# A change to a kernel

A Trainium2 kernel in Tile. Each change is traced through the code before it is run; then its result is given, and at the end why.

## The inputs

From the reference program:

~~~python
D_MODEL = 1024
BATCH = 1
SEQ = 256
DEPTH = 1
A_HEADS = 8
A_HEAD_DIM = 128
IDX_HEADS = 8
IDX_DIM = 64
TOPK_MAX = 256
Q_BLOCK = 128
REL_BUCKETS = 32
REL_MAX_DIST = 128
B_HEADS = 8
B_HEAD_DIM = D_MODEL // B_HEADS
B_CHUNK = 64
C_HEADS = 4
C_QK_DIM = 256
C_V_DIM = 512
C_CHUNK = 128
N_GROUPS = 4
EXPERTS_PER_GROUP = 8
N_EXPERTS = N_GROUPS * EXPERTS_PER_GROUP
EXPERT_TOPK = 2
D_EXPERT = 512
EPS = 1e-6
A_WIDTH = A_HEADS * A_HEAD_DIM
B_WIDTH = B_HEADS * B_HEAD_DIM
C_QK_WIDTH = C_HEADS * C_QK_DIM
C_V_WIDTH = C_HEADS * C_V_DIM
IN_SPLITS = (A_WIDTH, A_WIDTH, A_WIDTH, IDX_HEADS * IDX_DIM, IDX_DIM, IDX_HEADS,
             B_WIDTH, B_WIDTH, B_WIDTH, B_WIDTH,
             C_QK_WIDTH, C_QK_WIDTH, C_V_WIDTH, C_V_WIDTH,
             D_MODEL, D_MODEL, D_MODEL)
N_IN = sum(IN_SPLITS)
DEPTH_2 = 2
N_A = DEPTH_2 // 2
N_B = DEPTH_2 - N_A
D_FF = ((8 * D_MODEL // 3 + 127) // 128) * 128
FFN_RES_SCALE = 0.5
D_A = 2 * D_MODEL
CHUNK = 128
SGU_GROUPS = 8
def setup_inputs(seed=0):
    out = dict(first_inputs(seed))
    for name, value in second_inputs(seed + 1).items():
        if name != "x":
            out[name + "_2"] = value
    return out
def setup_inputs(seed=0):
    import zlib
    import numpy as np
    out = dict(_drawn_inputs(seed))
    spreads = {}
    factors = {'norm2_g': 2.765,
     'hgrn_norm_g': 4.145,
     'router_group_b': 64.0,
     'router_expert_b': 8.0,
     'ffn_norm_2': 3.866,
     'mix_norm_2': 3.916,
     'a_ln_g_2': 33.074,
     'a_ln_b_2': 32.238,
     'a_b_s_2': 4.81,
     'kv_norm_2': 20.349,
     'final_norm_2': 8.328}
    for name, (base, spread) in spreads.items():
        noise = np.random.default_rng([zlib.crc32(name.encode()), seed]).standard_normal(out[name].shape)
        drawn = base * np.exp(spread * noise) if base else spread * noise
        out[name] = jnp.asarray(drawn.astype(out[name].dtype))
    for name, factor in factors.items():
        out[name] = (out[name] * factor).astype(out[name].dtype)
    return out
~~~

## The kernel

This version passes the check below. Parts that the changes do not touch are left out, as marked.

~~~python
import numpy as np
from contextlib import ExitStack, contextmanager
import concourse.bass as bass
import concourse.tile as tile
from concourse import mybir
from concourse.bass import ds
F32 = mybir.dt.float32
F32R = mybir.dt.float32r
I32 = mybir.dt.int32
U8 = mybir.dt.uint8
AF = mybir.ActivationFunctionType
OP = mybir.AluOpType
# ... lines 13 to 16 left out
S = 256
KT = D // 128
NEG = -1.0e38
REPL = -3.4e38
EPS = 1e-6
NE = 32
DE = 512
CAP = 64
DFF = 2816
NF = DFF // 128
AH = 8
BH = 8
# ... lines 29 to 35 stand in the diff
TCK = dict(schedule_with_timeline_sim=True)
def pack_b(w):
    k, n = w.shape
    return w.reshape(k // 128, 128, n // 256, 256).transpose(2, 1, 0, 3).reshape(n // 256, 128, -1)
def pack_a(w):
    k, n = w.shape
    return w.reshape(k // 512, 4, 128, n // 512, 512).transpose(3, 0, 2, 1, 4).reshape(-1, 128, 2048)
def pack_o(w):
    k = w.shape[0]
    return w.reshape(k // 256, 2, 128, 1024).transpose(0, 2, 1, 3).reshape(k // 256, 128, 2048)
def col(v):
    return v.reshape(-1, 128).T
def constants():
    p = np.arange(128)
    out = {}
    ident = np.eye(128, dtype=np.float32)
    out["ident"] = ident
    out["anti"] = np.ascontiguousarray(ident[::-1])
# ... lines 54 to 57 left out
    for i in range(7):
        c = 1 << i
        m = (s // (2 * c) == t // (2 * c)) & ((s // c) % 2 == 0)
        lev.append(m[:, (p // c) % 2 == 1])
# ... lines 62 to 75 left out
    oh = np.zeros((128, 384), np.float32)
    oh[bucket, np.arange(384)] = 1.0
    out["bucket"] = oh
    sel = np.zeros((128, 136), np.float32)
    sel[:64, :64] = sel[:64, 64:128] = np.eye(64)
    sel[64:72, 128:] = np.eye(8)
    out["sel"] = sel
    out["before"] = (s < t).astype(np.float32)
    out["upto"] = (s <= t).astype(np.float32)
    out["iota"] = np.broadcast_to(np.arange(128, dtype=np.float32), (128, 128)).copy()
# ... lines 86 to 88 left out
CONST_1 = ["cneg", "sel", "dec", "cos", "sin", "bucket"]
CONST_0 = ["ident", "anti"]
CONST_M = ["before", "i2", "iota"]
# ... lines 92 to 95 left out
def pack(inp):
# ... lines 97 to 99 left out
    a["k0"] = cat_consts(CONST_0, cs)
# ... lines 101 to 104 left out
    a["ks"] = cat_consts(CONST_S, cs)
# ... lines 106 to 133 left out
    eg = g("expert_w_gate")[0].reshape(NE, 2, 4, 128, 512).transpose(0, 1, 3, 2, 4).reshape(NE, 2, 128, 2048)
    eu = g("expert_w_up")[0].reshape(NE, 2, 4, 128, 512).transpose(0, 1, 3, 2, 4).reshape(NE, 2, 128, 2048)
    ed = g("expert_w_down")[0].reshape(NE, 4, 128, 2, 512).transpose(0, 3, 2, 1, 4).reshape(NE, 2, 128, 2048)
# ... lines 137 to 154 left out
class Program:
    def __init__(self, tc, d, out, dbg=None, cap_limit=CAP):
# ... lines 157 to 164 left out
        self.ahead = []
# ... lines 166 to 181 left out
    def stage(self, ap, n=2048):
        if self.ahead:
            return self.ahead.pop(0)
        ws = self.stg.tile([128, 2048], F32, name="ws", bufs=WS)
# ... lines 186 to 188 left out
        return self.stg.tile(shape, dt, name="whd", bufs=1) if last else self.stg.tile(shape, dt, name="whl", bufs=WHL - 1)
    def load_ahead(self, aps):
        self.ahead = [self.stage(ap) for ap in aps]
# ... lines 192 to 195 left out
    def load_split(self, ap, kt, n=2048):
        nc = self.nc
        ws = self.stage(ap, n)
# ... lines 199 to 203 left out
        parts = []
# ... lines 205 to 235 left out
    def unit_b(self, ap, hi, lo, kt=KT, n=2, mid=None):
        w = self.weights(ap, kt)
        ps = self.psum.tile([128, n, S], F32, name="mm", tag="mm", bufs=4)
        for j in range(n):
            for k in range(kt):
                ins = self.mm3(ps[:, j], *w(k, j * 128, j * 128 + 128), hi[:, k], lo[:, k], k == 0, k == kt - 1)
# ... lines 242 to 246 left out
    def mms(self, n=1, tag="mm"):
        ps = [self.psum.tile([128, 512], F32, name=tag, tag=tag, bufs=4) for _ in range(n)]
        return ps if n > 1 else ps[0]
    def block_a(self, aps, hi, lo, mid=None, between=None):
        ps = self.mms(2)
        last = 4 * len(aps) - 1
# ... lines 253 to 266 left out
    def unit_o(self, acc, ap, pairs, first, last, mid=None):
        w = self.weights(ap, 2)
        if last:
            order = [(k, t, h) for t in range(2) for h in range(2) for k in range(2)]
        else:
            order = [(k, t, h) for k in range(2) for t in range(2) for h in range(2)]
        def mms(k, t, h):
            ts = slice(t * 128, t * 128 + 128)
            return self.mm3(acc[t][h], pairs[k][0][:, ts], pairs[k][1][:, ts], *w(k, h * 512, h * 512 + 512), first and k == 0, last and k == 1)
# ... lines 276 to 283 left out
    def evac(self, out, src, scale=None):
        self.flip ^= 1
        if self.flip:
            if scale is None:
                self.nc.scalar.copy(out, src)
            else:
                self.nc.scalar.activation(out, src, AF.Copy, scale=scale)
        else:
            if scale is None:
                self.nc.vector.tensor_copy(out, src)
            else:
                self.nc.vector.tensor_scalar(out, src, scale, None, op0=OP.mult)
    def rms(self, junk, name="rs"):
        nc = self.nc
        ss = self.small.tile([128, 2], F32, name="ss", bufs=2)
        rs = self.small.tile([128, 2], F32, name=name, bufs=2)
        for t in range(2):
            ins = nc.scalar.activation(junk, self.x[:, t], AF.Square, accum_out=ss[:, t:t + 1])
            if self.edge:
                self.chain(self.edge[1], ins)
        self.edge = None
# ... lines 305 to 307 left out
    def rms_twice(self, junk, gain):
        nc, small = self.nc, self.small
        ss = small.tile([128, 2, 2], F32, name="ss2")
        rs = small.tile([128, 2, 2], F32, name="rs2")
        out = small.tile([128, 2], F32, name="rs13")
        for i in range(2):
            for t in range(2):
                ins = nc.scalar.activation(junk, self.x[:, t], AF.Square, accum_out=ss[:, i, t:t + 1])
                if i == 0:
                    self.chain(self.edge[1], ins)
                    nc.vector.tensor_mul(self.x[:, t], self.x[:, t], gain)
        self.edge = None
# ... lines 320 to 326 left out
        def scale(after):
            for t in range(2):
                self.no_sync(nc.vector.tensor_scalar(self.x[:, t], self.x[:, t], rs[:, 0, t:t + 1], None, op0=OP.mult), after)
            self.dbg("x2", self.x)
        return out, scale
    def xt_split(self, specs, ahead=()):
        nc = self.nc
        def tile_of(t):
            ts = slice(t * 128, t * 128 + 128)
            edge = self.edge
            if edge and t == 0:
                self.fronts, self.nfront = {}, FRONT
                if ahead:
                    self.ready = [self.weights(ap, kt) for ap, kt in ahead]
                    edge[0].append(self.last_split[1])
                    edge[1].append(self.last_split[0])
# ... lines 343 to 345 left out
            pss = self.mms(2)
            for k in range(KT):
                ins = nc.tensor.transpose(pss[k % 2][:, (k // 2) * 128:(k // 2) * 128 + 128],
                                          self.x[:, t, k * 128:k * 128 + 128], self.ident)
            if edge and t == 0:
                if self.rest:
                    self.no_sync(self.rest(), ins)
                self.rest = None
                self.res(1, 0)
            for gain, hi, lo in specs:
                for k in range(KT):
                    if edge and t == 0 and k == 4:
# ... lines 358 to 360 left out
                    h = nc.scalar.activation(hi[:, k, ts], src, AF.Copy, scale=gain[:, k:k + 1])
                    l = nc.vector.scalar_tensor_tensor(lo[:, k, ts], src, gain[:, k:k + 1], hi[:, k, ts].bitcast(F32),
                                                       op0=OP.mult, op1=OP.subtract)
                    if edge:
                        self.chain(edge[0], l)
                        self.chain(edge[1], h)
                        self.fronts[t] = h, l
        return tile_of
    def t_split(self, src, hi, lo, n, gain=None):
        nc = self.nc
        for i in range(0, n, 2):
            ps = self.mms().rearrange("p (a b) -> p a b", a=2)
            for j in range(2):
                for t in range(2):
                    nc.tensor.transpose(ps[:, j, t * 128:t * 128 + 128], src(i + j, t), self.ident)
            c = slice(i, i + 2)
            if gain is None:
                self.split(hi[:, c], lo[:, c], ps)
            else:
                nc.scalar.activation(hi[:, c], ps, AF.Copy, scale=gain)
                nc.vector.scalar_tensor_tensor(lo[:, c], ps, gain, hi[:, c].bitcast(F32), op0=OP.mult, op1=OP.subtract)
    def row(self, pool, ap, n=1024, name="row", **kw):
        r = pool.tile([128, n], F32, name=name, **kw)
        self.nc.sync.dma_start(r, ap.to_broadcast([128, n]))
        return r
    def run(self):
        tc, nc, d = self.tc, self.nc, self.d
        with ExitStack() as es:
            self.main = es.enter_context(tc.tile_pool(name="main", bufs=1))
            self.small = es.enter_context(tc.tile_pool(name="small", bufs=1))
            self.pad(self.small, PADS[0], "pad0")
            self.stg = es.enter_context(tc.tile_pool(name="stg", bufs=3))
            self.psum = es.enter_context(tc.tile_pool(name="psum", bufs=4, space=PSUM))
            self.dram = es.enter_context(tc.tile_pool(name="scr", bufs=1, space=DRAM))
            main = self.main
            self.cm = main.tile([128, KT], F32, name="cm")
            nc.sync.dma_start(self.cm, d["c"])
            self.x = main.tile([128, 2, 1024], F32, name="x")
            for t in range(2):
                nc.sync.dma_start(self.x[:, t], d["x"][t * 128:t * 128 + 128])
            k0 = main.tile([128, 256], F32, name="k0")
            nc.sync.dma_start(k0, d["k0"])
            self.ident, self.anti = k0[:, :128], k0[:, 128:]
            self.ones = main.tile([128, 128], F32, name="ones")
            nc.vector.memset(self.ones, 1.0)
            self.mhalf = main.tile([128, 32], F32, name="mhalf")
# ... lines 407 to 413 stand in the diff
            eights = ExitStack()
            self.exs = eights.enter_context(tc.tile_pool(name="exs", bufs=1))
            self.slots = [self.exs.tile([128, 2048], F32, name="wp")]
            self.units = [(2 * p + j, u) for p in range(NE // 2) for u in range(6) for j in range(2)]
            self.nload = self.nuse = 0
            self.pad(self.exs, PADS[1], "pad1")
            self.b8p = eights.enter_context(tc.tile_pool(name="b8", bufs=1))
            with tc.tile_pool(name="mix", bufs=1) as self.mix:
                self.hybrid()
# ... lines 423 to 429 stand in the diff
            self.dbg("f0", self.x)
            with tc.tile_pool(name="sgu", bufs=1) as self.sgup:
                self.sgu()
            self.dbg("m0", self.x)
            self.ffn(1)
            self.kvp = es.enter_context(tc.tile_pool(name="kv", bufs=1))
            with tc.tile_pool(name="kvt", bufs=1) as kvt:
                self.ffn(2, between=self.kv(kvt))
            self.dbg("f1", self.x)
            with tc.tile_pool(name="sb", bufs=1) as self.sbp:
                self.stick()
            self.dbg("m1", self.x)
# ... lines 442 to 449 stand in the diff
        ss = self.small.tile([128, 2, 2], F32, name="ssl")
        rs = self.small.tile([128, 2], F32, name="rsl")
        order = []
        def finish(t, h):
            o = self.x[:, t, h * 512:h * 512 + 512]
            self.chain(order, nc.vector.scalar_tensor_tensor(o, o, rs[:, t:t + 1], g[:, h * 512:h * 512 + 512], op0=OP.mult, op1=OP.mult))
            nc.sync.dma_start(self.out[t * 128:t * 128 + 128, h * 512:h * 512 + 512], o)
        for t in range(2):
            if t:
                self.rest()
# ... lines 460 to 467 left out
            self.chain(order, nc.vector.scalar_tensor_tensor(b, b, 1.0 / D, a, op0=OP.mult, op1=OP.add))
# ... lines 469 to 471 left out
    def ada_first(self, xt):
        nc = self.nc
        units = {}
        for u in range(4):
            for chunk in (1, 0):
                if u or not chunk:
                    ws = self.b8([128, 2048], name="adaf")
                else:
                    ws = self.mix.tile([128, 2048], F32, name="adw", bufs=1)
                units[u, chunk] = ws
                nc.sync.dma_start(ws, self.d["ada"][chunk * 4 + u])
# ... lines 483 to 488 left out
        def row(u, chunk, n):
            ws, pr = units[u, chunk], self.mms(tag="bg")
            for k in range(n, KT):
                self.chain(pe, nc.tensor.matmul(pr[:1, :256], self.sc[:, k:k + 1], ws[:, k * 256:k * 256 + 256],
# ... lines 493 to 495 left out
        def sums(u, chunk, o, acc=None):
            ps, r = self.mms(tag="bg"), rows.get((u, chunk))
            for j in range(2):
                c = slice(j * 128, j * 128 + 128)
                if acc is not None:
                    self.chain(pe, nc.tensor.matmul(ps[:, j:j + 1], acc[:, c], self.ones[:, 0:1], start=True, stop=r is None))
                if r is not None:
                    self.chain(pe, nc.tensor.matmul(ps[:, j:j + 1], r[:, c], self.ones[:1, 0:1], start=acc is None, stop=True))
            c = slice(2 * u, 2 * u + 2)
            self.chain(dve, nc.vector.tensor_add(o[:, c], ps[:, :2], self.cc[:, 8 + 8 * chunk + 2 * u:10 + 8 * chunk + 2 * u]))
# ... lines 506 to 511 left out
        for u in range(4):
            c = slice(2 * u, 2 * u + 2)
# ... lines 514 to 519 left out
            self.chain(dve, nc.vector.scalar_tensor_tensor(a1[:, c], a1[:, c], 1.0, self.cc[:, c], op0=OP.add, op1=OP.mult))
            hs = []
            for k in (2 * u, 2 * u + 1):
                h = self.small.tile([128, S], F32, name="hn", tag="tmp", bufs=2)
                nc.scalar.activation(h, xt[u][:, k % 2], AF.Identity, bias=sh1[:, k:k + 1], scale=a1[:, k:k + 1])
                nc.scalar.copy(self.hi[:, k], h)
                hs.append(h)
            if u < 3:
                acc = weigh(u + 1)
            for k, h in zip((2 * u, 2 * u + 1), hs):
                self.chain(dve, nc.vector.tensor_sub(self.lo[:, k], h, self.hi[:, k].bitcast(F32)))
    def chain(self, order, ins):
        if order:
            self.no_sync(ins, order[-1])
        order.append(ins)
    def no_sync(self, later, earlier):
        self.tc.add_manual_dep(later.ins, earlier.ins.name,
                               mybir.DependencyInfo(mybir.DependencyClass.NoSync, mybir.DependencyReason.DATA),
                               reason="order")
    def weigh_sum(self, ws, acc, n=KT, order=None):
        for k in range(n):
            w, s = ws[:, k * 256:k * 256 + 256], self.sc[:, k:k + 1]
            if k == 0:
                ins = self.nc.vector.tensor_scalar(acc, w, s, None, op0=OP.mult)
            else:
                ins = self.nc.vector.scalar_tensor_tensor(acc, w, s, acc, op0=OP.mult, op1=OP.add)
            if order is not None:
                self.chain(order, ins)
    def sum_rows(self, acc, o, chunk, u):
        nc = self.nc
        ps = self.mms()
# ... lines 551 to 553 left out
    def ada_jobs(self, chunk, done):
# ... lines 555 to 557 left out
        def step(u):
# ... lines 559 to 563 left out
            ws = self.mix.tile([128, 2048], F32, name="adw", bufs=1)
            nc.sync.dma_start(ws, self.d["ada"][chunk * 4 + u])
            accs[u] = self.small.tile([128, 256], F32, name="acc", bufs=3)
            self.weigh_sum(ws, accs[u])
        return [lambda u=u: step(u) for u in range(5)]
    def ada_row(self, chunk, o):
        nc = self.nc
        ps = self.mms()
# ... lines 572 to 577 left out
    def later_ada(self):
        nc, d = self.nc, self.d
        def scale2(o):
            self.a2c = self.small.tile([128, KT], F32, name="a2c")
# ... lines 582 to 605 left out
    def b8(self, shape, dt=F32, name="b8"):
        return self.b8p.tile(shape, dt, name=name, tag="b8", bufs=NB8)
# ... lines 608 to 610 left out
    def hybrid(self):
        nc, d, mix = self.nc, self.d, self.mix
        hi, lo = self.hi, self.lo
# ... lines 614 to 616 left out
        xn = self.b8([128, 2, 1024], name="xn")
        rs = self.rms(xn[:, 0])
# ... lines 619 to 647 left out
        ps = self.mms()
# ... lines 649 to 651 left out
        ps = self.mms()
        nc.tensor.matmul(ps[:, :S], kk["sel"][:, :128], ikw, start=True, stop=True)
        for t in range(2):
            nc.tensor.matmul(ps[:, S + 8 * t:S + 8 * t + 8], ikw[:, t * 128:t * 128 + 128], kk["sel"][:, 128:], start=True, stop=True)
# ... lines 656 to 658 left out
        sel = [self.select(t, iq, ik, iw) for t in range(2)]
# ... lines 660 to 681 left out
        for _ in self.steps:
# ... lines 683 to 693 left out
        at = self.retention_scores(cqr, ckr)
# ... lines 695 to 715 left out
        s = self.small.tile([128, 512], F32, name="tmp", bufs=2)
# ... lines 717 to 735 left out
        ps = self.psum.tile([128, 512], F32, name="bg", tag="bg", bufs=4)
# ... lines 737 to 741 left out
        self.bias = self.b8([128, AH, S], name="bias")
# ... lines 743 to 802 left out
    def attend(self, pr, av, oa):
        nc, mix = self.nc, self.mix
        for h2 in range(4):
            po = self.mms(tag="bg").rearrange("p (a b) -> p a b", a=2)
            for j in range(2):
# ... lines 808 to 812 left out
                pt = mix.tile([128, 384], F32, name="pt", bufs=2)
# ... lines 814 to 820 left out
    def gated_decay(self, f, q):
# ... lines 822 to 869 left out
        for g in range(2):
            gs = slice(4 * g, 4 * g + 4)
# ... lines 872 to 875 left out
        for i in range(7):
            c = 1 << i
            for g in range(2):
                gs = slice(4 * g, 4 * g + 4)
# ... lines 880 to 884 left out
                nc.vector.tensor_mul(qv[:, :, 1], qv[:, :, 1], tv[:, :, 0:1].to_broadcast([128, nb, c]))
                nc.vector.tensor_mul(kv[:, :, 0], kv[:, :, 0], tv[:, :, 1:2].to_broadcast([128, nb, c]))
# ... lines 887 to 896 left out
    def decay_out(self, att, bi, ob):
        nc, mix = self.nc, self.mix
        att0, att1 = att
        out = (self.b8([128, BH, S], F32R, name="obh"), self.b8([128, BH, S], F32R, name="obl"))
        ms = self.small.tile([128, 16], F32, name="msb")
        rs = self.small.tile([128, 16], F32, name="rsb")
        pss = []
        for t in range(2):
            for g in range(2):
                ps = self.psum.tile([128, 4, 128], F32, name="bg", tag="bg", bufs=4)
                pss.append(ps)
                for j in range(4):
                    h = 4 * g + j
                    hc = slice(h * 128, h * 128 + 128)
# ... lines 911 to 921 left out
        for t in range(2):
            for g in range(2):
                for j in range(4):
                    h = 4 * g + j
                    hc = slice(h * 128, h * 128 + 128)
# ... lines 927 to 929 left out
        self.t_split(lambda c, t: ob[:, t, c * 128:c * 128 + 128], out[0], out[1], BH, gain=self.cc[:, 128:129])
# ... lines 931 to 933 left out
    def rotate(self, a):
        nc = self.nc
        cos = self.kk["cos"][:, None, :].to_broadcast([128, CH, S])
        sin = self.kk["sin"][:, None, :].to_broadcast([128, CH, S])
        e, o = a[:, :, 0], a[:, :, 1]
        tmp = self.b8([128, 2, CH, S], name="rot")
        nc.vector.tensor_mul(tmp[:, 0], o, sin)
        nc.vector.tensor_mul(tmp[:, 1], e, sin)
        nc.vector.tensor_mul(e, e, cos)
        nc.vector.tensor_sub(e, e, tmp[:, 0])
        nc.vector.tensor_mul(o, o, cos)
        nc.vector.tensor_add(o, o, tmp[:, 1])
        return a
    def retention_scores(self, q, k):
        nc = self.nc
        dec = self.kk["dec"].rearrange("p (h t) -> p h t", h=CH)
        at = self.b8([128, CH, 384], name="attc")
        for h in range(CH):
# ... lines 952 to 956 left out
            nc.vector.tensor_mul(at[:, h, :256], ps[:, :256], dec[:, h])
            nc.vector.tensor_mul(at[:, h, 256:], ps[:, 256:], dec[:, h, :128])
        return at
    def retention(self, at, v, oc):
        nc = self.nc
        out = [(self.b8([128, 8, S], F32R, name="och"), self.b8([128, 8, S], F32R, name="ocl")) for _ in range(2)]
        for t in range(2):
# ... lines 964 to 966 left out
            for h in range(CH):
                hc = slice(h * 512, h * 512 + 512)
                ps = self.psum.tile([128, 512], F32, name="bg", tag="bg", bufs=4)
                pss.append(ps)
                if t == 0:
                    nc.tensor.matmul(ps, at[:, h, :128], v[0][:, hc], start=True, stop=True)
                else:
                    nc.tensor.matmul(ps, at[:, h, 128:256], v[0][:, hc], start=True, stop=False)
                    nc.tensor.matmul(ps, at[:, h, 256:], v[1][:, hc], start=False, stop=True)
# ... lines 976 to 978 left out
            nc.gpsimd.tensor_tensor(out=rs, in0=ms, in1=self.mhalf[:, :CH], op=OP.pow)
            for h in range(CH):
                hc = slice(h * 512, h * 512 + 512)
                nc.vector.scalar_tensor_tensor(oc[t][:, hc], pss[h], rs[:, h:h + 1], oc[t][:, hc], op0=OP.mult, op1=OP.mult)
        for z in range(2):
            self.t_split(lambda c, t: oc[t][:, (8 * z + c) * 128:(8 * z + c) * 128 + 128], out[z][0], out[z][1], 8)
        self.dbg("och0", out[0][0].bitcast(F32))
        self.dbg("och1", out[1][0].bitcast(F32))
        return Cat(out[0][0], out[1][0]), Cat(out[0][1], out[1][1])
    def experts(self):
# ... lines 989 to 999 stand in the diff
            rank, topi, gates = self.route(km)
# ... lines 1001 to 1032 stand in the diff
            self.residual(yp, self.gt2)
    def load_slot(self):
        if self.nload < len(self.units):
# ... lines 1036 to 1060 stand in the diff
        if pend is not None:
# ... lines 1062 to 1076 stand in the diff
            V.tensor_copy(gs[j * 64:j * 64 + 64], po[j * 64:j * 64 + 64, 256 + j:257 + j])
        nc.scalar.copy(ot, po[:, :S])
        ahead()
# ... lines 1080 to 1096 stand in the diff
        before, iota = km[:, :128], km[:, 192:320]
        while self.nload < NSLOT:
            self.load_slot()
        def sm(n, name):
            return small.tile([128, 2, n], F32, name=name)
        ones = self.exs.tile([128, 128], F32R, name="ones_r")
        nc.gpsimd.tensor_copy(ones, self.ones)
        earlier = self.exs.tile([128, 128], F32R, name="before_r")
        nc.gpsimd.tensor_copy(earlier, before)
        pm, two = small.tile([128, 4], F32, name="pm"), sm(8, "two")
        nc.gpsimd.tensor_scalar(pm, iota[:, :4], -100.0, None, op0=OP.add)
        nc.gpsimd.memset(two, -NEG)
# ... lines 1109 to 1114 stand in the diff
        def turn(t, q):
            for k in range(4 * q, 4 * q + 4):
                ins = nc.tensor.transpose(pss[t][q][:, (k % 4) * 128:(k % 4) * 128 + 128], self.x[:, t, k * 128:k * 128 + 128], self.ident)
            return ins
        def evac(t, q):
            c = xT[:, t, 4 * q:4 * q + 4].rearrange("p a b -> p (a b)")
            if q and t:
                self.chain(edge[0], V.tensor_copy(c, pss[t][q]))
            else:
                self.chain(edge[1], nc.scalar.copy(c, pss[t][q]))
        def square(t, h):
            self.chain(edge[1], nc.scalar.activation(junk, self.x[:, t, h * 512:h * 512 + 512], AF.Square, accum_out=ss[:, t, h:h + 1]))
        def logits(t):
# ... lines 1128 to 1130 left out
            V.tensor_scalar(ss[:, t, 0:1], ss[:, t, 0:1], 1.0 / D, EPS, op0=OP.mult, op1=OP.add)
            V.scalar_tensor_tensor(ss[:, t, 1:2], ss[:, t, 1:2], 1.0 / D, ss[:, t, 0:1], op0=OP.mult, op1=OP.add)
            ins = nc.gpsimd.tensor_tensor(out=rs[:, t:t + 1], in0=ss[:, t, 1:2], in1=self.mhalf[:, :1], op=OP.pow)
            V.scalar_tensor_tensor(lg[:, t], pl, rs[:, t:t + 1], self.base, op0=OP.mult, op1=OP.add)
            return ins
        turn(0, 0)
        self.no_sync(self.rest(), turn(0, 1))
        self.res(1, 0)
        square(0, 0)
        square(0, 1)
        evac(0, 0)
        evac(0, 1)
        turn(1, 0)
# ... lines 1144 to 1157 stand in the diff
        V.tensor_reduce(gm, lg[:, :, :4], axis=AX.X, op=OP.max)
        V.tensor_tensor(og, lg[:, :, :4], gm.to_broadcast([128, 2, 4]), op=OP.is_equal)
        V.tensor_mul(og, og, pm[:, None].to_broadcast([128, 2, 4]))
        V.tensor_reduce(gi, og, axis=AX.X, op=OP.min)
        V.tensor_tensor(og, pm[:, None].to_broadcast([128, 2, 4]), gi.to_broadcast([128, 2, 4]), op=OP.is_equal)
        og4 = og[:, :, :, None].to_broadcast([128, 2, 4, 8])
        ig, m8, rp, ssel = sm(8, "ig"), sm(8, "m8r"), sm(8, "rp"), sm(8, "ssel")
        ip = small.tile([128, 2, 4, 8], F32, name="ip")
        V.tensor_mul(ip, lg[:, :, 4:].rearrange("p a (g e) -> p a g e", g=4), og4)
        V.tensor_reduce(ig, ip.rearrange("p a g e -> p a e g"), axis=AX.X, op=OP.add)
        for t in range(2):
            V.max(out=m8[:, t], in_=ig[:, t])
        V.tensor_copy(two[:, :, :2], m8[:, :, :2])
        for t in range(2):
# ... lines 1172 to 1178 stand in the diff
        pt = self.mms()[:, :NE]
        for t in range(2):
            nc.tensor.matmul(pt, ones, sel[:, t], start=(t == 0), stop=(t == 1))
        rank = small.tile([128, 2, NE], F32, name="rank")
        V.tensor_scalar(rank, sel.bitcast(F32), -1000.0, 1000.0, op0=OP.mult, op1=OP.add)
        V.tensor_add(rank, rank, pk)
        top = small.tile([128, 1], F32, name="top")
        topi = small.tile([1, 1], I32, name="topi")
        V.tensor_reduce(top, pt, axis=AX.X, op=OP.max)
        V.tensor_copy(topi, top[0:1])
        self.dbg("rank", rank)
        def gates():
            ws, den = sm(8, "wsel"), sm(1, "den")
            gate = small.tile([128, 2, NE], F32, name="gate")
            V.tensor_sub(ge, lg[:, :, :4], gm.to_broadcast([128, 2, 4]))
            nc.scalar.activation(ge, ge, AF.Exp)
            V.tensor_sub(ws, ig, m8[:, :, 0:1].to_broadcast([128, 2, 8]))
            nc.scalar.activation(ws, ws, AF.Exp)
            V.tensor_mul(ws, ws, ssel)
            V.tensor_reduce(den, ws, axis=AX.X, op=OP.add)
            V.tensor_reduce(gs, ge, axis=AX.X, op=OP.add)
            V.tensor_mul(den, den, gs)
            V.reciprocal(den, den)
            V.tensor_mul(ws, ws, den.to_broadcast([128, 2, 8]))
            V.tensor_mul(gate.rearrange("p a (g e) -> p a g e", g=4), og4, ws[:, :, None, :].to_broadcast([128, 2, 4, 8]))
            self.dbg("gate", gate)
            rgs = small.tile([128, NE, 4], F32, name="rgs")
            nc.gpsimd.tensor_copy(rgs[:, :, 0:2], rank.rearrange("p a e -> p e a"))
            nc.gpsimd.tensor_copy(rgs[:, :, 2:4], gate.rearrange("p a e -> p e a"))
            return gate, rgs
        return rank, topi, gates
    def overflow(self, topi, rgs, iota):
        nc, d, tc, exs = self.nc, self.d, self.tc, self.exs
        C = self.cap_limit
        n = nc.values_load(topi[0:1, 0:1], min_val=0, max_val=S)
        rg = self.dram.tile([NE, 128, 4], F32, name="rgscr")
        def mm():
            return self.psum.tile([128, 512], F32, name="mm", tag="mm", bufs=4)
        with tc.If(n > C):
            nc.sync.dma_start(rg.rearrange("e p c -> p e c"), rgs)
            with tc.For_i(0, NE) as e:
                with tc.tile_pool(name="ov", bufs=1) as ov:
# ... lines 1221 to 1226 left out
                    for c0 in range(C, S, 128):
                        oh, ot = [self.exw.tile([128, S], F32, name="ot", bufs=2).rearrange("p (t s) -> p t s", t=2)
                                  for _ in range(2)]
                        rc = ov.tile([128, 2], F32, name="rc")
                        nc.vector.tensor_scalar(rc, r[:, 0:2], float(-c0), None, op0=OP.add)
                        for t in range(2):
                            nc.vector.tensor_scalar(oh[:, t], iota, rc[:, t:t + 1], None, op0=OP.is_equal)
                        ps = mm()
                        for t in range(2):
                            nc.tensor.transpose(ps[:, t * 128:t * 128 + 128], oh[:, t], self.ident)
                        for t in range(2):
                            nc.tensor.matmul(ps[:, 256:257], oh[:, t], r[:, 2 + t:3 + t], start=(t == 0), stop=(t == 1))
                        nc.vector.tensor_copy(ot, ps[:, :256].rearrange("p (t s) -> p t s", t=2))
                        gs = ov.tile([128, 1], F32, name="ogs")
                        nc.vector.tensor_copy(gs, ps[:, 256:257])
# ... lines 1242 to 1254 stand in the diff
                        for ft in range(4):
                            nc.tensor.transpose(ps[:, ft * 128:ft * 128 + 128], s[:, ft * 128:ft * 128 + 128], self.ident)
                        nc.vector.tensor_copy(at, ps)
                        for h in range(2):
                            c = slice(h * 512, h * 512 + 512)
                            ps = mm()
                            for ft in range(4):
                                nc.tensor.matmul(ps, at[:, ft * 128:ft * 128 + 128], weight(4 + h, ft * 512),
                                                 start=(ft == 0), stop=(ft == 3))
                            dn = exs.tile([128, 512], F32, name="odn", tag="act")
                            nc.vector.scalar_tensor_tensor(dn, ps, gs, self.gt2[:, c], op0=OP.mult, op1=OP.mult)
                            for t in range(2):
                                ps = mm()
                                nc.tensor.matmul(ps, ot[:, t], dn, start=True, stop=True)
                                nc.vector.tensor_add(self.x[:, t, c], self.x[:, t, c], ps)
    def ffn(self, i, final=None, between=iter(())):
        nc, d = self.nc, self.d
        n = NF // 2
        with self.tc.tile_pool(name="ffn", bufs=1) as fp:
            gain = self.cc[:, 64 + 8 * i:72 + 8 * i]
            if final is not None:
                both = self.small.tile([128, KT], F32, name="gg")
                nc.vector.tensor_mul(both, gain, self.cc[:, 56:64])
                gain = both
            xt = self.xt_split([(gain, self.hi, self.lo)], [(d["w_fi"][i, z], KT) for z in range(2 if final is None else 1)])
            xt(0)
            if final is not None:
                self.behind, self.nfront = self.fronts[0], FRONT
                self.ready.append(self.load_split(d["w_fi"][i, 1], KT))
                self.behind, self.nfront = None, 0
            pairs = {}
            def pair(u):
                ah = fp.tile([128, 2, S], F32R, name="fh", bufs=3)
                al = fp.tile([128, 2, S], F32R, name="fl", bufs=3)
                pairs[u] = [(ah[:, j], al[:, j]) for j in range(2)]
                return ah, al
            a = fp.tile([128, 2, S], F32, name="fa")
            ps = self.mms(2)
            for z in range(2):
                w = self.weights(d["w_fi"][i, z], KT)
                for t in range(2):
                    ts = slice(t * 128, t * 128 + 128)
                    for k in range(KT):
                        self.mm3(ps[t][:, z * S:z * S + S], self.hi[:, k, ts], self.lo[:, k, ts], *w(k), k == 0, k == KT - 1)
                    if z == t == 0:
                        xt(1)
            junk = fp.tile([128, 1024], F32, name="xn")
            if final is None:
                rs = self.rms(junk)
            else:
                rs, scale = self.rms_twice(junk, final)
            self.rs = rs
            for t in range(2):
                s = fp.tile([128, S], F32, name="fs", bufs=2)
                nc.scalar.activation(s, ps[t][:, :S], AF.Silu, scale=rs[:, t:t + 1])
                ins = nc.vector.scalar_tensor_tensor(a[:, t], ps[t][:, S:], rs[:, t:t + 1], s, op0=OP.mult, op1=OP.mult)
            acc = self.acc4()
            for u in range(1, n):
                g, v = fp.tile([128, 2, S], F32, name="fg", bufs=2), fp.tile([128, 2, S], F32, name="fu", bufs=2)
                pg = self.unit_b(d["w_fi"][i, 2 * u], self.hi, self.lo)
# ... lines 1315 to 1319 left out
                if u == 1 and final is None:
                    self.t_split(lambda c, t: a[:, t, c * 128:c * 128 + 128], *pair(0), 2)
                pv = self.unit_b(d["w_fi"][i, 2 * u + 1], self.hi, self.lo)
                if u == 1 and final is not None:
# ... lines 1324 to 1326 left out
                    self.t_split(lambda c, t: a[:, t, c * 128:c * 128 + 128], *pair(0), 2)
                    scale(ins)
                nc.vector.tensor_mul(v, pv, row)
                nc.vector.tensor_mul(v, v, g)
                self.split(*pair(u), v)
# ... lines 1332 to 1335 left out
    def token_row(self, pool, rs, after):
        nc = self.nc
        dg = pool.tile([128, 2, 128], F32, name="rdiag")
        for t in range(2):
            nc.vector.tensor_scalar(dg[:, t], self.ident, rs[:, t:t + 1], None, op0=OP.mult)
        ps = self.mms()[:, :S]
        self.no_sync(nc.tensor.matmul(ps, self.ones, dg, start=True, stop=True), after)
        row = pool.tile([128, S], F32, name="rrow")
        nc.scalar.copy(row, ps)
        return row[:, None, :].to_broadcast([128, 2, S])
    def residual(self, acc, scale):
        nc = self.nc
        self.edge = [], []
        def res(t, h):
            c = slice(h * 512, h * 512 + 512)
            x = self.x[:, t, c]
            if isinstance(scale, float):
                ins = nc.vector.scalar_tensor_tensor(x, acc[t][h], scale, x, op0=OP.mult, op1=OP.add)
            else:
                tmp = self.small.tile([128, 512], F32, name="tmp", bufs=2)
                self.chain(self.edge[0], nc.vector.tensor_mul(tmp, acc[t][h], scale[:, c]))
                ins = nc.vector.tensor_add(x, x, tmp)
            self.chain(self.edge[0], ins)
        self.res = res
    def sgu(self):
        nc, d, sp, small = self.nc, self.d, self.sgup, self.small
# ... lines 1362 to 1369 left out
        xt = self.xt_split([(self.cc[:, 96:104], self.hi, self.lo)], [(d["w_sv"][z], 4) for z in range(2)])
# ... lines 1371 to 1387 left out
        rs = small.tile([128, 2], F32, name="lnr")
# ... lines 1389 to 1450 left out
        ps = self.block_a([d["w_kv"][0], d["w_kv"][1]], kh, kl)
        kv = kt.tile([128, 2, 2, 512], F32, name="kvx")
        rs = self.rs
# ... lines 1454 to 1471 left out
    def stick(self):
# ... lines 1473 to 1487 left out
        rs = self.rms(sp.tile([128, 1024], F32, name="xn"))
# ... lines 1489 to 1497 left out
        def first():
            before = self.last_mm
            ps = self.mms().rearrange("p (a b) -> p a b", a=2)
            for j in range(2):
                for t in range(2):
                    ins = nc.tensor.transpose(ps[:, j, t * 128:t * 128 + 128], q0[:, t, j * 128:j * 128 + 128], self.ident)
# ... lines 1504 to 1514 left out
                be = sp.tile([128, 4 * S], F32, name="be", bufs=4)
# ... lines 1516 to 1535 left out
        def values(g):
            oh = sp.tile([128, 2, S], F32R, name="oh", bufs=2)
            ol = sp.tile([128, 2, S], F32R, name="ol", bufs=2)
            pts = []
            for j in range(4):
                pt = self.mms()
# ... lines 1542 to 1546 left out
                ptt = sp.tile([128, 384], F32, name="pt", bufs=4)
# ... lines 1548 to 1553 left out
            po = self.mms().rearrange("p (a b) -> p a b", a=2)
            for i in range(2):
                for z in range(2):
                    pt = pts[2 * i + z]
# ... lines 1558 to 1579 left out
def build(arrays, out_ap, nc, dbg=None, **kw):
    aps = {n: nc.dram_tensor("in_" + n, v.shape, mybir.dt.from_np(v.dtype), kind="ExternalInput").ap() for n, v in arrays.items()}
# ... lines 1582 to 1592 left out
~~~

## The check

Each version is built for the chip and then run in the instruction-level simulator with its race detector on. The run must end, and the outputs must be finite and agree with the reference within bounds. A version can fail by a data race, a semaphore race, a deadlock, NaN or inf, wrong values, a read of memory that it has not written, or a refusal by the build. The simulator fills memory that was never written with NaN and refuses most reads of bytes that still belong to an earlier tile. Tile gives a tile its slot at its first write; tiles of one tag take their slots in the order in which the code first writes them, while other ready work may be reordered; a deadlock over slots is found when the kernel is built.

## Change 1, to the kernel above

~~~diff
--- before.py
+++ after.py
@@ -29,7 +29,7 @@
 CH = 4
 NB8 = 9
 WS, WHL, WH2 = 3, 3, 3
-NE_B8, NE_MIX, NSLOT = 8, 4, 19
+NE_B8, NE_MIX, NSLOT = 7, 4, 17
 ADA_EVERY, ADA_FROM = 3, 6
 FRONT = 4
 PADS = 320, 128, 128, 224
@@ -407,7 +407,7 @@
             nc.vector.memset(self.mhalf, -0.5)
             self.cc = main.tile([128, d["cols"].shape[1]], F32, name="cc")
             nc.sync.dma_start(self.cc, d["cols"])
-            self.parts()
+            self.hi, self.lo = [main.tile([128, KT, S], F32R, name=n) for n in ("hi", "lo")]
             self.modscr = self.dram.tile([6, 1024], F32, name="modscr")
             self.rowp = es.enter_context(tc.tile_pool(name="rowp", bufs=1))
             self.km = self.rowp.tile([128, 320], F32, name="km")
@@ -423,7 +423,6 @@
             fg = self.row(self.rowp, d["rows"][0:1], name="fg", tag="row", bufs=2)
             self.experts()
             eights.close()
-            self.parts()
             self.whx = es.enter_context(tc.tile_pool(name="whx", bufs=1))
             self.pad(self.whx, PADS[2], "pad2")
             self.ffn(0, fg)
@@ -442,8 +441,6 @@
             g = self.row(self.rowp, d["rows"][1:2], name="fing", tag="row", bufs=2)
             self.ffn(3)
             self.last_norm(g)
-    def parts(self):
-        self.hi, self.lo = [self.main.tile([128, KT, S], F32R, name=n, tag="hl", bufs=2) for n in ("hi", "lo")]
     def last_norm(self, g):
         nc = self.nc
         junk = self.small.tile([128, 512], F32, name="sqj", bufs=1)
@@ -989,11 +986,9 @@
         nc, tc, d, V = self.nc, self.tc, self.d, self.nc.vector
         km, C, exs = self.km, self.cap_limit, self.exs
         iota = km[:, 192:320]
-        self.xn, spare = [self.main.tile([128, 2, 1024], F32, name=n, tag="hl", bufs=2) for n in ("xnr", "wr")]
         with tc.tile_pool(name="exw", bufs=1) as self.exw:
-            self.slots.append(spare.rearrange("p a c -> p (a c)"))
             self.slots += [self.b8([128, 2048], name="we") for _ in range(NE_B8)]
-            xgs = self.b8([128, 2, KT, 2, CAP], name="xg")
+            xgs = [self.b8([128, KT, 4, CAP], name="xg") for _ in range(2)]
             self.slots += [self.exw.tile([128, 2048], F32, name="wx", bufs=NE_MIX) for _ in range(NE_MIX)]
             self.slots += [self.stg.tile([128, 2048], F32, name="ws", bufs=WS) for _ in range(WS)]
             self.slots += [self.whl([128, 2048], F32, False) for _ in range(WHL - 1)]
@@ -1001,32 +996,35 @@
             self.dhl = self.whl([128, 2, 2, 512], F32R, True)
             yp = self.acc4()
             ohs = {}
-            def places(p):
-                e2 = slice(2 * p, 2 * p + 2)
-                ohs[p] = oh = exs.tile([128, 2, 2, CAP], F32, name="oh", bufs=2)
-                V.tensor_tensor(oh, iota[:, None, None, :CAP].to_broadcast([128, 2, 2, CAP]),
-                                rank[:, :, e2, None].to_broadcast([128, 2, 2, CAP]), op=OP.is_equal)
+            self.pe = []
+            def places(q):
+                e4 = slice(4 * q, 4 * q + 4)
+                ohs[q] = oh = exs.tile([128, 2, 4, CAP], F32R, name="oh", bufs=2)
+                V.tensor_tensor(oh, iota[:, None, None, :CAP].to_broadcast([128, 2, 4, CAP]),
+                                rank[:, :, e4, None].to_broadcast([128, 2, 4, CAP]), op=OP.is_equal)
                 if C < CAP:
-                    V.memset(oh[..., C:], 0.0)
-            def gather(p):
-                oh, xg = ohs[p], xgs[:, p % 2]
-                for k0 in range(0, KT, 4):
-                    ps = self.mms().rearrange("p (k a c) -> p k a c", k=4, a=2)
-                    for k in range(k0, k0 + 4):
-                        for t in range(2):
-                            nc.tensor.matmul(ps[:, k - k0], self.xn[:, t, k * 128:k * 128 + 128], oh[:, t], start=(t == 0), stop=(t == 1))
-                        gain, shift = self.a2c[:, k:k + 1], self.sh2c[:, k:k + 1]
-                        nc.scalar.activation(xg[:, k], ps[:, k - k0], AF.Identity, bias=shift, scale=gain)
+                    V.memset(oh[..., C:].bitcast(F32), 0.0)
+            def gather(q, ks):
+                oh, xg = ohs[q], xgs[q % 2]
+                parts = [(hz, t) for t in range(2) for hz in (self.hl, self.hh)]
+                for k in ks:
+                    ps = self.mms()[:, :4 * CAP].rearrange("p (a c) -> p a c", a=4)
+                    for i, (hz, t) in enumerate(parts):
+                        self.chain(self.pe, nc.tensor.matmul(ps, hz[:, t, k * 128:k * 128 + 128], oh[:, t], start=(i == 0), stop=(i == 3)))
+                    gain, shift = self.a2c[:, k:k + 1], self.sh2c[:, k:k + 1]
+                    nc.scalar.activation(xg[:, k], ps, AF.Identity, bias=shift, scale=gain)
             places(0)
             gate, rgs = gates()
-            gather(0)
+            gather(0, range(4))
             pend = None
             for p in range(NE // 2):
+                q, ks = p // 2 + 1, range(4 * (p % 2), 4 * (p % 2) + 4)
                 def ahead():
-                    if p + 1 < NE // 2:
-                        places(p + 1)
-                        gather(p + 1)
-                pend = self.pair(p, xgs[:, p % 2], ohs[p], gate, yp, pend, ahead)
+                    if 4 * q < NE:
+                        if p % 2 == 0:
+                            places(q)
+                        gather(q, ks)
+                pend = self.pair(p, xgs[p // 2 % 2], ohs[p // 2], gate, yp, pend, ahead, gather)
                 if p == 0:
                     self.overflow(topi, rgs, iota)
             self.spread(*pend)
@@ -1036,25 +1034,26 @@
             ins = self.nc.sync.dma_start(self.slots[self.nload % NSLOT], self.d["w_e"][self.units[self.nload]])
             self.nload += 1
             return ins
-    def both(self, outs, xs, ks, w, order):
+    def both(self, ps, xs, ks, last):
         ws = [self.slots[(self.nuse + j) % NSLOT] for j in range(2)]
         self.nuse += 2
         for k in ks:
-            for ps, c in outs:
-                for j in range(2):
-                    ins = self.nc.tensor.matmul(ps[j * 64:j * 64 + 64], xs(k)[j], w(ws[j], k, c), start=(k == 0), stop=(k == order[1]))
-                    self.chain(order[0], ins)
+            for j in range(2):
+                o = k % 4 * 512
+                self.chain(self.pe, self.nc.tensor.matmul(ps[j * 64:j * 64 + 64], xs[:, k, j], ws[j][:, o:o + 512],
+                                                          start=(k == 0), stop=(k == last)))
         for _ in range(2):
             self.load_slot()
-    def pair(self, p, xg, oh, gate, yp, pend, ahead):
-        nc, exs, V = self.nc, self.exs, self.nc.vector
-        e0, order = 2 * p, []
+    def pair(self, p, xg, oh, gate, yp, pend, ahead, gather):
+        nc, exs, V, pe = self.nc, self.exs, self.nc.vector, self.pe
+        j0, e0 = 2 * p % 4, 2 * p
         ps = []
         for z in range(2):
             ps.append(self.mms())
             for u in range(2):
-                self.both([(ps[z], 0)], lambda k: [xg[:, k, j] for j in range(2)], range(4 * u, 4 * u + 4),
-                          lambda w, k, c: w[:, k % 4 * 512:k % 4 * 512 + 512], (order, KT - 1))
+                self.both(ps[z], xg[:, :, j0:j0 + 2], range(4 * u, 4 * u + 4), KT - 1)
+                if p == 0 and z == 0 and u == 0:
+                    gather(0, range(4, KT))
         a = exs.tile([128, 512], F32, name="act")
         nc.scalar.activation(a, ps[0], AF.Silu)
         V.tensor_mul(a, a, ps[1])
@@ -1062,15 +1061,15 @@
             self.spread(*pend)
         pt = self.mms()
         for ft in range(4):
-            nc.tensor.transpose(pt[:, ft * 128:ft * 128 + 128], a[:, ft * 128:ft * 128 + 128], self.ident)
-        at = exs.tile([128, 4, 2, CAP], F32, name="actT")
+            self.chain(pe, nc.tensor.transpose(pt[:, ft * 128:ft * 128 + 128], a[:, ft * 128:ft * 128 + 128], self.ident))
+        at = self.small.tile([128, 4, 2, CAP], F32, name="actT", tag="tmp", bufs=2)
         nc.scalar.copy(at.rearrange("p a b c -> p (a b c)"), pt)
         po = self.mms()
-        o2 = [oh[:, t].rearrange("p a c -> p (a c)") for t in range(2)]
-        for t in range(2):
-            nc.tensor.transpose(po[:, t * 128:t * 128 + 128], o2[t], self.ident)
-        for t in range(2):
-            nc.tensor.matmul(po[:, 256:258], o2[t], gate[:, t, e0:e0 + 2], start=(t == 0), stop=(t == 1))
+        o2 = [oh[:, t, j0:j0 + 2].rearrange("p a c -> p (a c)").bitcast(F32) for t in range(2)]
+        for t in range(2):
+            self.chain(pe, nc.tensor.transpose(po[:, t * 128:t * 128 + 128], o2[t], self.ident))
+        for t in range(2):
+            self.chain(pe, nc.tensor.matmul(po[:, 256:258], o2[t], gate[:, t, e0:e0 + 2], start=(t == 0), stop=(t == 1)))
         ot = self.exw.tile([128, S], F32R, name="ot", bufs=2)
         gs = self.small.tile([128, 1], F32, name="gsl", bufs=2)
         for j in range(2):
@@ -1080,17 +1079,16 @@
         dh, dl = self.dhl[:, 0], self.dhl[:, 1]
         for h in range(2):
             pd = self.mms()
-            self.both([(pd, 0)], lambda k: [at[:, k, j] for j in range(2)], range(4),
-                      lambda w, k, c: w[:, k * 512:k * 512 + 512], (order, 3))
+            self.both(pd, at, range(4), 3)
             nc.scalar.activation(dh[:, h], pd, AF.Copy, scale=gs)
             V.scalar_tensor_tensor(dl[:, h], pd, gs, dh[:, h].bitcast(F32), op0=OP.mult, op1=OP.subtract)
         return p, dh, dl, ot, yp
     def spread(self, p, dh, dl, ot, yp):
         for h in range(2):
             for t in range(2):
-                o = ot[:, t * 128:t * 128 + 128]
-                self.nc.tensor.matmul(yp[t][h], o, dl[:, h], start=(p == 0), stop=False)
-                self.nc.tensor.matmul(yp[t][h], o, dh[:, h], start=False, stop=(p == NE // 2 - 1))
+                for i, part in enumerate((dl, dh)):
+                    self.chain(self.pe, self.nc.tensor.matmul(yp[t][h], ot[:, t * 128:t * 128 + 128], part[:, h],
+                                                              start=(p == 0 and i == 0), stop=(p == NE // 2 - 1 and i == 1)))
     def route(self, km):
         nc, d, small = self.nc, self.d, self.small
         V, edge = nc.vector, self.edge
@@ -1109,6 +1107,8 @@
         junk = self.exs.tile([128, 512], F32, name="act")
         xT = self.whl([128, 2, KT, 128], F32, True)
         ss, rs, lg = sm(2, "ssr"), small.tile([128, 2], F32, name="rsr"), sm(36, "lg")
+        hh = self.hh = self.hi.rearrange("p (a k) t -> p a (k t)", a=2)
+        hl = self.hl = self.lo.rearrange("p (a k) t -> p a (k t)", a=2)
         for h in range(2):
             self.res(0, h)
         pss = [self.mms(2) for _ in range(2)]
@@ -1144,14 +1144,15 @@
         square(1, 0)
         self.res(1, 1)
         logits(0)
-        self.chain(edge[1], nc.scalar.activation(self.xn[:, 0], self.x[:, 0], AF.Copy, scale=rs[:, 0:1]))
+        self.chain(edge[1], nc.scalar.activation(hh[:, 0], self.x[:, 0], AF.Copy, scale=rs[:, 0:1]))
+        self.chain(edge[0], V.scalar_tensor_tensor(hl[:, 0], self.x[:, 0], rs[:, 0:1], hh[:, 0].bitcast(F32), op0=OP.mult, op1=OP.subtract))
         evac(1, 0)
         turn(1, 1)
         evac(1, 1)
         square(1, 1)
         logits(1)
         self.chain(edge[1], nc.scalar.activation(junk[:, :1], self.ones[:, :1], AF.Exp))
-        self.chain(edge[1], nc.scalar.activation(self.xn[:, 1], self.x[:, 1], AF.Copy, scale=rs[:, 1:2]))
+        self.chain(edge[1], nc.scalar.activation(hh[:, 1], self.x[:, 1], AF.Copy, scale=rs[:, 1:2]))
         self.res = self.rest = self.edge = None
         self.dbg("x1", self.x)
         gm, ge, gs, gi, og = sm(1, "gm"), sm(4, "ge"), sm(1, "gs"), sm(1, "gi"), sm(4, "og")
@@ -1172,7 +1173,8 @@
             V.match_replace(out=rp[:, t], in_to_replace=two[:, t], in_values=ig[:, t], imm_value=REPL)
         V.tensor_tensor(ssel, rp, ig, op=OP.not_equal)
         sel = small.tile([128, 2, NE], F32R, name="sel")
-        V.tensor_mul(sel.rearrange("p a (g e) -> p a g e", g=4), og4, ssel[:, :, None, :].to_broadcast([128, 2, 4, 8]))
+        found = V.tensor_mul(sel.rearrange("p a (g e) -> p a g e", g=4), og4, ssel[:, :, None, :].to_broadcast([128, 2, 4, 8]))
+        self.no_sync(V.scalar_tensor_tensor(hl[:, 1], self.x[:, 1], rs[:, 1:2], hh[:, 1].bitcast(F32), op0=OP.mult, op1=OP.subtract), found)
         pk = self.mms()[:, :2 * NE].rearrange("p (a b) -> p a b", a=2)
         nc.tensor.matmul(pk, earlier, sel, start=True, stop=False)
         nc.tensor.matmul(pk[:, 1], ones, sel[:, 0], start=False, stop=True)
@@ -1242,13 +1244,16 @@
                         pz = [mm() for _ in range(2)]
                         for k in range(KT):
                             ps = mm()[:, :128]
-                            for t in range(2):
-                                nc.tensor.matmul(ps, self.xn[:, t, k * 128:k * 128 + 128], oh[:, t], start=(t == 0), stop=(t == 1))
+                            parts = [(hz, t) for hz in (self.hh, self.hl) for t in range(2)]
+                            for i, (hz, t) in enumerate(parts):
+                                nc.tensor.matmul(ps, hz[:, t, k * 128:k * 128 + 128].bitcast(F32), oh[:, t],
+                                                 start=(i == 0), stop=(i == 3))
                             xg = ov.tile([128, 128], F32, name="oxg", bufs=2)
                             nc.scalar.activation(xg, ps, AF.Identity, bias=self.sh2c[:, k:k + 1], scale=self.a2c[:, k:k + 1])
                             for z in range(2):
                                 nc.tensor.matmul(pz[z], xg, weight(2 * z + k // 4, k % 4 * 512), start=(k == 0), stop=(k == KT - 1))
-                        s, at = [exs.tile([128, 512], F32, name=n) for n in ("act", "actT")]
+                        s = exs.tile([128, 512], F32, name="act")
+                        at = self.small.tile([128, 512], F32, name="actT", tag="tmp", bufs=2)
                         nc.scalar.activation(s, pz[0], AF.Silu)
                         nc.vector.tensor_mul(s, s, pz[1])
                         ps = mm()
~~~

### Trace

1. The hunks in order.
- Constants: NE_B8 8→7, NSLOT 19→17.
- `run`: `hi`, `lo` become plain `main` tiles, allocated once. The second `parts()` and the tag "hl" go.
- `experts`: `xn` and `spare` are removed. `xgs` is two b8 tiles [128,8,4,64]. `oh` is F32R [128,2,4,64]. `gather(q, ks)` uses four F32R matmuls per k, chained on `self.pe`.
- `both`/`pair`: one PE chain, `gather(0, 4..7)` inside pair 0, `at` moved to `small` tag "tmp".
- `spread`: the same matmuls, chained.
- `route`: `hh`/`hl` views of `hi`/`lo`, written by ACT and DVE.
- `overflow`: gather from `hh`/`hl` bitcast to F32, `at` in tag "tmp" inside the `If`.

2. Does the slot list match NSLOT? Old: wp 1 + spare 1 + 8 + 4 + WS 3 + (WHL−1) 2 = 19. New: 1 + 7 + 4 + 3 + 2 = 17, equal to the constant. Units are 16·6·2 = 192. Each pair calls `both` 4 + 2 = 6 times, 2 slots each, so 12·16 = 192. Load n goes to slot n%17 and use n reads slot n%17. Load 17 is written after the matmuls of uses 0 and 1, and overwrites slot 0, which use 0 has read.

3. Tag "b8" has bufs 9. Old: 8 + one xgs of 2·8·2·64·4 = 8192 B. New: 7 + two of 8·4·64·4 = 8192 B. Nine tiles in nine slots of the same size.

4. SBUF growth. `main` holds two 8 KiB tiles as before. In `exs`, `oh` goes from 1 KiB×2 to 2 KiB×2 (+2 KiB) and "actT" (2 KiB) leaves. Tag "tmp" is already sized 2048 B by [128,512] F32, and `at` is 4·2·64·4 = 2048 B. The net change is zero.

5. Who writes `hh`/`hl` before the first read? The view "p (a k) t -> p a (k t)" gives [128,2,1024]. `hh[:,0]` then `hl[:,0]` are written after `logits(0)`, which writes `rs[:,0]`. `hh[:,1]` follows `logits(1)`. `hl[:,1]` is written after `found`, still in `route`, before `gather(0, range(4))`. The mixer's reads of `hi`/`lo` are earlier accesses of the same tiles, so the overwrite is tracked. The later `xt_split` rewrite in `ffn(0)` follows the gathers on the same tiles. The removed `parts()` carried only slot releases, which these same-tile dependencies replace.

6. Chains in `route`. `hl[:,0]` joins `edge[0]` (DVE) after `res(1,1)` and before `evac(1,1)`'s DVE copy. It needs `hh[:,0]` on ACT, which needs `rs[:,0]` from `logits(0)`. All of these lie earlier in the code. `no_sync(hl1, found)` also points backward, so no cycle forms from these edges.

7. Gather values. `ps` is [128,4,64] = 256 fp32, half a bank of its own "mm" tile. `start` is on i=0 only and `stop` on i=3. The sum is lo0·oh0 + hi0·oh0 + lo1·oh1 + hi1·oh1, and hi + lo restores x·rs. `oh` holds 0/1, exact in F32R. Both operands are F32R, each written under that dtype by ACT or DVE. The memset is skipped at C = CAP = 64.

8. Indices by hand.
- p=0: `places(0)`, gather k 0..3, then `both` u=0 reads k 0..3. `gather(0, range(4, KT))` is written before u=1 reads k 4..7. `ahead`: q=1, `places(1)`, k 0..3 into `xgs[1]`.
- p=1: q=1, k 4..7. It reads `xgs[0]` with j0=2, experts 2,3, matching e0=2.
- p=2: reads `xgs[1]`, complete. q=2 writes `xgs[0]` k 0..3, after its last reader in p=1.
- p=13: q=7, 28<32, finishing `xgs[1]`. p=14, 15: q=8, skipped, reading `xgs[7%2]`, `ohs[7]`.

`xg[:, :, j0:j0+2]` indexed `[:, k, j]` is [128,64]. `at[:, k, j]` is likewise, with o = k·512. `o2` merges two adjacent 64-blocks into 128 columns, and the bitcast makes it F32 against F32 `ident` and `gate`.

9. `oh` has bufs 2. `places(2)` in p=2 needs the slot of `ohs[0]`, last read by the `o2` matmuls of p=1. `ohs[1]` stays live through p=3, and `places(3)` at p=4 follows. Two suffice.

10. Tag "mm" has bufs 4, and `yp` comes from `acc4`, whose lines are left out. The tight point is p=0: ps0 is open, then four gather tiles g4..g7 are written. ps0, g4, g5, g6 take four slots. g7 needs g4, freed by its ACT activation, which depends only on g4's matmuls earlier in the chain. ps0 continues afterwards. In the later part: ps0, ps1, pt, po, then four gather tiles, then pd twice. ps0 and ps1 are freed by Silu and the multiply, pt by the `at` copy, po by `gs` and `ot`. Each release depends on PE work earlier in the chain, so the rotation advances.

11. `spread(pend)` in pair p+1 reads `dh`/`dl` before that pair's rewrite, which comes later in code. `start` falls on p=0, i=0 and `stop` on p=15, i=1, the flags of the old lines.

12. Tag "tmp" across the `If`. `overflow` is called right after pair 0. Pair 0's `at` is last read by its `both(pd, ...)`, ahead of the `If` in code, so at most that one of two slots is held. Inside, `range(64, 256, 128)` gives c0 = 64, 192, two `at` tiles, each released after its down matmuls. Can the `If`, a discrete block, cut the PE chain? The edge from pair 1's first matmul points back to pair 0's last `pd` matmul, before the block, and `overflow` adds nothing to `self.pe`. The `residual` tmp tiles come after `spread`, when the last `at` is released. Earlier `res(...)` tmp tiles in `route` finish before pair 0.

13. Overflow gather. With `router_group_b` scaled by 64 the branch probably runs. `oh` there is the F32 "ot" tile, and `hz...bitcast(F32)` makes both operands F32. Four accumulations hi0, hi1, lo0, lo1 go into `mm()[:, :128]`, one group per bank. `hh`/`hl` are complete before the `If` and not rewritten until `ffn(0)`. The `weight` helper's lines are left out. It shares no printed name with the removed `spare` or `xn`, and both printed reads of `self.xn` are replaced.

14. Weighing. Counts, slots, indices and first writes all close. The riskiest new access is `both` reading `xg` k 4..7 in pair 0, closed by `gather(0, range(4, KT))` under `p == 0 and z == 0 and u == 0`. Next is the four-slot "mm" rotation under a fixed PE chain, closed in step 10. Remaining risk lies in build checks on F32R and F32 views and on chain edges spanning the `If`. No printed line shows a fault, so the version is expected to pass.

Verdict before the run: it passes the check (chance of passing: 73 in 100).

### Result

The version deadlocked.

~~~text
DeadlockException: Deadlock detected!
Tile ws_7571 (needed by I-7572, InstDMACopy from kernel.py::186) is waiting for a slot of tag 'ws' (without tag= or offset=, a tile's tag is its name) of pool 'stg' (bufs=3); all of that tag's slots are held by ws_5092, ws_5093, ws_5094.
Tile fing_15078 (needed by I-15079, InstDMACopy from kernel.py::384) is waiting for a slot of tag 'row' of pool 'rowp' (bufs=2); all of that tag's slots are held by fg_5074, row5_4060.
Tile oh_5994 (needed by I-5995, InstTensorTensor from kernel.py::1003) is waiting for a slot of tag 'oh' (without tag= or offset=, a tile's tag is its name) of pool 'exs' (bufs=2); all of that tag's slots are held by oh_5244, oh_5373.
Tile ot_5459 (needed by I-5440, BassTileConditionalBlock from kernel.py::1219) is waiting for a slot of tag 'ot' (without tag= or offset=, a tile's tag is its name) of pool 'exw' (bufs=2); only 1 of that tag's slots is held (by ot_5368), but this control-flow block can't start until as many are free as its body uses.
If the tiles on a line above must be live at the same time, raise bufs= for their tag or give some of them another tag.
  line 1595, in kernel: build(arrays, out, nc)
  line 1587, in build: with tile.TileContext(nc, **TCK) as tc:
~~~

## Trying a fix

The `ot` line names the root: the `If` block needs both `ot` slots, because its body takes `oh` and `ot` from that tag, while pair 0's `ot_5368` holds one. Its only readers are the matmuls of `spread`, which pair 1 issues. Change 1 chained these on `self.pe` behind pair 1's first `both` matmuls. Those first-write `mm` tiles, which follow the `mm` tiles of the `If` in tag order. So the `If` waits for `spread`, and `spread` waits for the `If`. The lines for `oh_5994` (needs pair 1's reads of `ohs[0]`), `ws_7571` and `fing_15078` likely follow from this block. As long as the body takes its tiles from tag `ot` with these two slots, pair 0's `spread` must be able to run before the `If`. Issuing it before `overflow` does that and keeps the chain.

~~~diff
--- before.py
+++ after.py
@@ -1027,4 +1027,6 @@
                 pend = self.pair(p, xgs[p // 2 % 2], ohs[p // 2], gate, yp, pend, ahead, gather)
                 if p == 0:
+                    self.spread(*pend)
+                    pend = None
                     self.overflow(topi, rgs, iota)
             self.spread(*pend)
~~~

Pair 0's `spread` then follows only pair 0's own matmuls and `dh`, `dl`, `ot`, so both `ot` slots come free before the `If`. Pair 1 receives `None` and skips its call; every pair is still spread once, in order, with unchanged flags. No tile or byte is added. The remaining risk is a fault the deadlock hid: an F32R check, a race, or another tag in left-out lines of the `If`. That weighs less than the closed cycle. Chance of passing: 82 in 100.

The patched version passed the check.

The run confirms that running pair 0's `spread` ahead of the `If` ends the deadlock; it was not run on a chip. The patch cures the fault; for pair 0 alone it gives up the placing of `spread` behind pair 1's first `both` matmuls. "follows only pair 0's own matmuls" is too narrow: the chain also holds `gather(1, range(4))`, issued through `ahead` inside pair 0.

## Why change 1 failed

As the message puts it for tag `ot`, this control-flow block can't start until as many slots are free as its body uses, here both. The order of first writes within a tag, which the check states, closes the cycle, an edge that the message does not name. Before the change, `spread` carried no chain, so it could run ahead of the block although the code writes it later.

On a chip. The build stops while the instructions are being ordered, so no program exists and nothing reaches a chip.

The trace in hindsight. Step 12 went wrong. It asked "Can the `If`, a discrete block, cut the PE chain?" and looked for tiles still live at the `If` under tag "tmp" alone. Its remark that "`overflow` adds nothing to `self.pe`" is true, and the chain across the `If` stands in the patched version, but it does not show that the block can start. Step 13 noted "`oh` there is the F32 "ot" tile" without counting the body's tiles of that tag. Step 11 placed `spread(pend)` in pair p+1 but checked only `dh`/`dl` and flags, and step 1 dismissed the hunk as "the same matmuls, chained".

The printed code showed it: `return p, dh, dl, ot, yp`, `overflow` called at `p == 0`, and the newly chained `spread` behind pair 1's eight slot uses (4 `both` calls × 2). The counts in steps 2 to 4 and the indices in step 8 recount correctly. Step 10 left out the block's own demand on "mm", so its "the rotation advances" does not hold across the block. Step 14 relied on it, and its "No printed line shows a fault" was false.

To carry over. When a change adds ordering edges around a `tc.If`, list every tag the block's body allocates and count the tiles of that tag still live at entry. Where these leave fewer free slots than the body uses, check that the last uses of enough of them can still run before the block, without waiting for anything that must follow it.
